# A change to a kernel

A Trainium2 kernel in raw Bass. Each change is traced through the code before it is run; then its result is given, and at the end why.

## The inputs

From the reference program:

~~~python
D_MODEL = 1024
BATCH = 1
SEQ = 512
DEPTH = 1
DEC_BATCH = 1
DEC_SEQ = 1024
PAST_LEN = 128
H_RET = 8
DK_RET = 64
DV_RET = 64
RET_CHUNK = 128
H_MLA = 4
MLA_Q_RANK = 256
MLA_KV_RANK = 128
MLA_NOPE = 128
MLA_ROPE = 64
MLA_V = 128
Q_BLOCK = 128
ROPE_BASE = 10000.0
D_MIX = H_RET * DV_RET + H_MLA * MLA_V
D_IN = 2 * H_RET * DK_RET + 2 * H_RET * DV_RET + MLA_Q_RANK + MLA_KV_RANK + MLA_ROPE
N_GROUPS = 4
EXPERTS_PER_GROUP = 8
N_EXPERTS = N_GROUPS * EXPERTS_PER_GROUP
TOP_K = 2
D_EXPERT = 512
MOE_BLOCK = 128
EPS = 1e-6
kernel_name = 'hymba_retnet_mla_hmoe_encoder'
_drawn_inputs = setup_inputs
def setup_inputs(seed: int = 0) -> dict:
    key = jax.random.key(seed)
    ks = jax.random.split(key, 20)
    f32 = jnp.float32
    nrm = lambda k, shape, scale: jax.random.normal(k, shape, f32) * scale
    base_decay = -(5.0 + jnp.arange(H_RET, dtype=f32)) * math.log(2.0)
    return {
        'x_prompt': nrm(ks[0], (BATCH, SEQ, D_MODEL), 1.0),
        'x_sample': nrm(ks[1], (DEC_BATCH, DEC_SEQ, D_MODEL), 1.0),
        'g_mix': 1.0 + nrm(ks[2], (DEPTH, D_MODEL), 0.01),
        'w_in': nrm(ks[3], (DEPTH, D_MODEL, D_IN), D_MODEL ** -0.5),
        'ret_log_decay': base_decay[None, None, :] + nrm(ks[4], (DEPTH, 2, H_RET), 0.1),
        'ret_gn_g': 1.0 + nrm(ks[5], (DEPTH, H_RET * DV_RET), 0.01),
        'mla_q_norm_g': 1.0 + nrm(ks[6], (DEPTH, MLA_Q_RANK), 0.01),
        'w_q_up': nrm(ks[7], (DEPTH, MLA_Q_RANK, H_MLA * (MLA_NOPE + MLA_ROPE)), MLA_Q_RANK ** -0.5),
        'mla_kv_norm_g': 1.0 + nrm(ks[8], (DEPTH, MLA_KV_RANK), 0.01),
        'w_kv_up': nrm(ks[9], (DEPTH, MLA_KV_RANK, H_MLA * (MLA_NOPE + MLA_V)), MLA_KV_RANK ** -0.5),
        'w_out': nrm(ks[10], (DEPTH, D_MIX, D_MODEL), D_MIX ** -0.5),
        'g_ffn': 1.0 + nrm(ks[11], (DEPTH, D_MODEL), 0.01),
        'w_router_group': nrm(ks[12], (DEPTH, D_MODEL, N_GROUPS), D_MODEL ** -0.5),
        'w_router_expert': nrm(ks[13], (DEPTH, D_MODEL, N_EXPERTS), D_MODEL ** -0.5),
        'w_exp_gate': nrm(ks[14], (DEPTH, N_EXPERTS, D_MODEL, D_EXPERT), D_MODEL ** -0.5),
        'w_exp_up': nrm(ks[15], (DEPTH, N_EXPERTS, D_MODEL, D_EXPERT), D_MODEL ** -0.5),
        'w_exp_down': nrm(ks[16], (DEPTH, N_EXPERTS, D_EXPERT, D_MODEL), D_EXPERT ** -0.5),
        'g_final': 1.0 + nrm(ks[17], (D_MODEL,), 0.01),
    }
def setup_inputs(seed=0):
    import zlib
    import numpy as np
    out = dict(_drawn_inputs(seed))
    spreads = {}
    factors = {'g_mix': 3.03,
     'ret_gn_g': 5.763,
     'mla_q_norm_g': 8.0,
     'mla_kv_norm_g': 7.256,
     'g_ffn': 3.097,
     'g_final': 5.744}
    for name, (base, spread) in spreads.items():
        noise = np.random.default_rng([zlib.crc32(name.encode()), seed]).standard_normal(out[name].shape)
        drawn = base * np.exp(spread * noise) if base else spread * noise
        out[name] = __import__('jax').numpy.asarray(drawn.astype(out[name].dtype))
    for name, factor in factors.items():
        out[name] = (out[name] * factor).astype(out[name].dtype)
    return out
~~~

## The kernel

This version passes the check below. Parts that the changes do not touch are left out, as marked.

~~~python
from contextlib import ExitStack
import numpy as np
import concourse.bass as bass
from concourse import mybir
F32 = mybir.dt.float32
F32R = mybir.dt.float32r
BF16 = mybir.dt.bfloat16
I32 = mybir.dt.int32
U32 = mybir.dt.uint32
ALU = mybir.AluOpType
ACT = mybir.ActivationFunctionType
AX = mybir.AxisListType
P = 128
D = 1024
KD = D // P
SEQS = ((0, 4), (4, 8))
TILES = 12
TOK = TILES * P
HR, DR = 8, 64
# ... lines 20 to 27 left out
class Steps:
    def __init__(self, eng, sem, per):
        self.eng, self.sem, self.per, self.base, self.n = eng, sem, per, 0, 0
    def begin(self, i):
        self.base, self.n = i * self.per, 0
    def end(self):
        assert self.n == self.per, (self.n, self.per)
    def done(self, ins):
# ... lines 36 to 43 left out
    for half in (0, 1):
        body(0, half, False)
    with eng.Fori(1, tiles // 2 - 1) as r:
        for half in (0, 1):
            body(r, half, False)
    for half in (0, 1):
        body(tiles // 2 - 1, half, half == 1)
def settle_waits(eng, tick):
    eng.sem_inc(tick, 1)
def three_passes(pe, out, st_hi, st_lo, mv_hi, mv_lo, first, last):
    pe.matmul(out, st_hi, mv_hi, start=first, stop=False)
    pe.matmul(out, st_hi, mv_lo, start=False, stop=False)
    return pe.matmul(out, st_lo, mv_hi, start=False, stop=last)
def phase_sems(nc, ctx):
    sems = []
    def clear():
# ... lines 60 to 66 left out
def phase_project(nc, x_all, w_in, g_mix, g_q, g_kv, rope, ident_d, log_decay, gn_g, dist_d, index_d, span_d, mid, mixT):
    with ExitStack() as ctx:
        def sb(name, shape, dt=F32):
            return ctx.enter_context(nc.sbuf_tensor("a_" + name, shape, dt))
        sems = phase_sems(nc, ctx)
        def sem(name):
            return phase_sem(nc, sems, "a_" + name)
        N = TILES
        NST = 6
        HW = DR // 2
        w_hi, w_lo = sb("w_hi", [P, 3, KD, 512], F32R), sb("w_lo", [P, 3, KD, 512], F32R)
        x_sb = sb("x_sb", [P, 2, D])
        xT_hi, xT_lo = sb("xT_hi", [P, 2, D], F32R), sb("xT_lo", [P, 2, D], F32R)
        late = sb("late", [P, NST, 512])
# ... lines 81 to 90 left out
        ident = sb("ident", [P, P])
# ... lines 92 to 101 left out
        gate = [late[:, i] for i in range(2)]
# ... lines 103 to 122 left out
        s_whi, s_wlo = sem("whi"), sem("wlo")
        s_x = [sem("x0"), sem("x1")]
        s_xt, s_hi, s_lo = sem("xt"), sem("hi"), sem("lo")
# ... lines 126 to 138 left out
        s_pg, s_gate, s_gate2 = sem("pg"), sem("gate"), sem("gate2")
# ... lines 140 to 144 left out
        for first, tiles in SEQS:
# ... lines 146 to 156 left out
        def _(sp):
# ... lines 158 to 163 left out
            def load_w(m):
                k, cols, _, _, raw = piece(m)
# ... lines 166 to 219 left out
        def _(pool):
            nc.gpsimd.memset(eps[:], EPS).then_inc(s_eps, 1)
            w_v = w_in.rearrange("(p k) n -> p k n", k=KD)
            for m in range(2 * KD, 5 * KD):
                k, cols, _, _, raw = piece(m)
# ... lines 225 to 248 left out
        def _(pe):
# ... lines 250 to 258 left out
            def project(g, n, out, ks):
                w = COLS[g][1]
                for k in ks:
                    if n == (0 if g in (V, K) else N):
                        pe.wait_ge(s_wlo, g * KD + k + 1)
                    rows = slice(k * P, (k + 1) * P)
# ... lines 265 to 282 left out
            def scores(t, odd):
# ... lines 284 to 292 left out
                rows = slice(odd * DR, (odd + 1) * DR)
                for pair in range(HR // 2):
                    cols = slice(pair * P, (pair + 1) * P)
# ... lines 296 to 563 left out
        def _(dve):
            def lo_of_x(n):
                for b in range(2):
                    cols = slice(b * 512, (b + 1) * 512)
# ... lines 568 to 623 left out
            def scan(t, part):
# ... lines 625 to 627 left out
                for i in due:
                    _, rows, a, b = scan_steps[i]
# ... lines 630 to 784 left out
W_QN, W_KT, W_VT, W_QR, W_CAT = 0, 1024, 1536, 2048, 2560
def phase_latent(nc, mid, w_cat, w_out, rope, ident_d, mixT, w_fold):
    SCALE = float(NOPE + ROPE) ** -0.5
    BLK = TILES // 4
    with ExitStack() as ctx:
        def sb(name, shape, dt=F32):
            return ctx.enter_context(nc.sbuf_tensor("c_" + name, shape, dt))
        sems = phase_sems(nc, ctx)
        def sem(name):
            return phase_sem(nc, sems, "c_" + name)
        ident = sb("ident", [P, P])
        angles = sb("angles", [P, TILES, 2, DR])
        work = sb("work", [P, 4096])
        w_hi, w_lo = sb("w_hi", [P, W_CAT], F32R), sb("w_lo", [P, W_CAT], F32R)
# ... lines 799 to 806 left out
        nmax, total, share = (sb(n, [P, 2]) for n in ("nmax", "total", "share"))
# ... lines 808 to 822 left out
        s_whi, s_wlo, s_ohi, s_olo = sem("whi"), sem("wlo"), sem("ohi"), sem("olo")
# ... lines 824 to 830 left out
        s_s, s_peak, s_exp, s_share, s_pn = sem("s"), sem("peak"), sem("exp"), sem("share"), sem("pn")
# ... lines 832 to 836 left out
        NU = len(units)
        halves = [SEQS[s][1] // 4 for s, _, _, _ in units]
        done = [sum(halves[:u]) for u in range(NU + 1)]
# ... lines 840 to 873 left out
        def _(pe):
# ... lines 875 to 892 left out
            def queries(b):
                pe.wait_ge(s_mlo, 2)
                cols = slice(b * 512, (b + 1) * 512)
# ... lines 896 to 904 left out
            def rotary(n):
                pe.wait_ge(s_wlo, 2)
                pe.wait_ge(s_vhi if n % 2 == 0 else s_vlo, n // 2 + 1)
                for j in range(2):
                    for k in range(2):
                        cols = slice((2 * n + j) * P, (2 * n + j + 1) * P)
# ... lines 911 to 928 left out
            def fold(h):
# ... lines 930 to 933 left out
                rows = slice(W_VT + h * P, W_VT + (h + 1) * P)
                for c in range(2):
                    cols = slice(c * 512, (c + 1) * 512)
# ... lines 937 to 961 left out
            def scores(u):
                s, h, b, j = units[u]
                first, tiles = SEQS[s]
# ... lines 965 to 988 left out
            def weigh(g):
                s, h, b = groups[g]
                first, tiles = SEQS[s]
# ... lines 992 to 1010 left out
        def _(act):
            act.wait_ge(s_w, 16)
            nc.scalar.copy(w_hi[:, 0:W_VT], w_raw[:, 0:W_VT]).then_inc(s_whi, 1)
            def split_tile(t):
                act.wait_ge(s_ct[t % 3], 16 * (t // 3 + 1))
                cols = slice(t * P, (t + 1) * P)
                x3 = stage[t % 3].rearrange("p (k i) -> p k i", k=4)
                nc.scalar.copy(cq_hi[:, :, cols], x3[:, 0:2, :])
                nc.scalar.copy(key_hi[:, :, cols], x3[:, 2:4, :]).then_inc(s_chi, 1)
# ... lines 1020 to 1023 left out
            def take_values(b):
                act.wait_ge(s_v, 2 * b + 1)
                nc.scalar.copy(v_hi[:, 4 * b:4 * b + 4, :].rearrange("p t d -> p (t d)"), po[:]).then_inc(s_vhi, 1)
# ... lines 1027 to 1042 left out
            def split_out(h):
# ... lines 1044 to 1048 left out
                nc.scalar.copy(w_hi[:, 0:1024], o_raw[h % 2]).then_inc(s_ohi, 1)
# ... lines 1050 to 1059 left out
            nc.scalar.activation(w_hi[:, W_QR:W_CAT], w_raw[:, W_QR:W_CAT], ACT.Copy, scale=SCALE).then_inc(s_whi, 1)
# ... lines 1061 to 1107 left out
            def take_hi(u):
                g, j = u // 4, u % 4
                for i, c in enumerate(banks(u)):
                    act.wait_ge(s_pt, done[u] + i + 1)
# ... lines 1112 to 1116 left out
            def take_out(g):
# ... lines 1118 to 1122 left out
                nc.scalar.copy(oT[:, g % 2, :], po[:]).then_inc(s_oev, 1)
# ... lines 1124 to 1132 left out
        def _(dve):
            nc.vector.memset(key_lo[DR:P, 1, :].bitcast(F32), 0.0).then_inc(s_zero, 1)
            dve.wait_ge(s_whi, 1)
            nc.vector.tensor_tensor(w_lo[:, 0:W_VT], w_raw[:, 0:W_VT], w_hi[:, 0:W_VT].bitcast(F32),
                                    ALU.subtract).then_inc(s_wlo, 1)
            def split_tile(t):
                dve.wait_ge(s_chi, t + 1)
                cols = slice(t * P, (t + 1) * P)
# ... lines 1141 to 1145 left out
                nc.vector.tensor_tensor(key_lo[0:DR, 1, cols], x3[0:DR, 3, :], key_hi[0:DR, 1, cols].bitcast(F32),
                                        ALU.subtract).then_inc(s_clo, 1)
            def take_m(c):
                cols = slice(c * 512, (c + 1) * 512)
                dve.wait_ge(s_mhi, c + 1)
                nc.vector.scalar_tensor_tensor(out=m_lo[:, cols], in0=pt[:, cols], scalar=SCALE,
                                               in1=m_hi[:, cols].bitcast(F32), op0=ALU.mult,
                                               op1=ALU.subtract).then_inc(s_mlo, 1)
# ... lines 1154 to 1157 left out
            def take_queries(b):
                for h in range(HM):
                    cols = slice(b * 512, (b + 1) * 512)
                    dve.wait_ge(s_qhi, HM * b + h + 1)
                    nc.vector.tensor_tensor(q_lo[:, h, cols], ps[h // 2][:, (h % 2) * 512:(h % 2 + 1) * 512],
                                            q_hi[:, h, cols].bitcast(F32), ALU.subtract).then_inc(s_qlo, 1)
# ... lines 1164 to 1180 left out
            def rot_lo(n):
                dve.wait_ge(s_rhi, n + 1)
                hi, lo = (rot[:, n % 2, :, :, a * DR:(a + 1) * DR] for a in range(2))
                nc.vector.tensor_tensor(lo, lo, hi, ALU.subtract).then_inc(s_rlo, 1)
            def split_out(h):
                dve.wait_ge(s_ohi, h + 1)
                nc.vector.tensor_tensor(w_lo[:, 0:1024], o_raw[h % 2], w_hi[:, 0:1024].bitcast(F32),
                                        ALU.subtract).then_inc(s_olo, 1)
# ... lines 1189 to 1194 left out
            nc.vector.scalar_tensor_tensor(out=w_lo[:, W_QR:W_CAT], in0=w_raw[:, W_QR:W_CAT], scalar=SCALE,
                                           in1=w_hi[:, W_QR:W_CAT].bitcast(F32), op0=ALU.mult,
                                           op1=ALU.subtract).then_inc(s_wlo, 1)
# ... lines 1198 to 1234 left out
            def normalize(u):
# ... lines 1236 to 1238 left out
                nc.vector.reciprocal(share[:, one], total[:, one]).then_inc(s_share, 1)
                dve.wait_ge(s_share, u + 1)
                if u >= 2:
                    dve.wait_ge(s_pt, done[u - 1])
                nc.vector.tensor_scalar(pn_sb[u % 2][:, 0:S], p_sb[u % 2][:, 0:S], share[:, one], None,
                                        ALU.mult).then_inc(s_pn, 1)
            def take_lo(u):
                j = u % 4
                for i, c in enumerate(banks(u)):
                    dve.wait_ge(s_phi, done[u] + i + 1)
                    nc.vector.tensor_tensor(pT3_lo[:, 4 * i:4 * i + 4, j * P:(j + 1) * P],
                                            pt[:, c * 512:(c + 1) * 512].rearrange("p (k i) -> p k i", k=4),
                                            pT3_hi[:, 4 * i:4 * i + 4, j * P:(j + 1) * P].bitcast(F32),
                                            ALU.subtract).then_inc(s_plo, 1)
# ... lines 1253 to 1261 left out
NE, NG, EPG = 32, 4, 8
FE = 512
ROWS = TILES * P
MORE = 2 * ROWS // (P + 1)
AHEAD = 5
NBLK = NE + MORE + AHEAD
NEVER = 1.0e30
NOWHERE = 1 << 20
def phase_mix(nc, mixT, x_all, w_out, w_fold, g_ffn, w_rg, w_re, ident_d, route_d, blocks_d, x_mid, h_rows, table,
              gates, blocks, n_pairs, s_tick, s_tock, raw, s_raw0, w_exp, shares):
    with ExitStack() as ctx:
        def sb(name, shape, dt=F32):
            return ctx.enter_context(nc.sbuf_tensor("d_" + name, shape, dt))
        sems = phase_sems(nc, ctx)
        def sem(name):
            return phase_sem(nc, sems, "d_" + name)
        ident = sb("ident", [P, P])
        route = sb("route", [P, 2 * NE + 2 * P])
        e_id, e_grp = route[:, 0:NE], route[:, NE:2 * NE]
        before, ones = route[:, 2 * NE:2 * NE + P], route[:, 2 * NE + P:]
        stage = sb("stage", [P, 3, D])
        w_hi, w_lo = sb("w_hi", [P, KD, D], F32R), sb("w_lo", [P, KD, D], F32R)
# ... lines 1284 to 1288 left out
        x2, h_sb, hT = sb("x2", [P, 2, D]), sb("h_sb", [P, 2, D]), sb("hT", [P, D])
# ... lines 1290 to 1308 left out
        who, gone, base = (sb(n, [P, MORE + AHEAD]) for n in ("who", "gone", "base"))
# ... lines 1310 to 1312 left out
        pp = ctx.enter_context(nc.psum_tensor("d_pp", [P, 512], F32))
        s_const, s_init, s_zero = sem("const"), sem("init"), sem("zero")
        s_raw = [sem(f"raw{i}") for i in range(3)]
        s_whi, s_wlo = sem("whi"), sem("wlo")
        s_in, s_xr = ([sem(f"{n}{i}") for i in range(2)] for n in ("in", "xr"))
        s_mhi, s_mlo, s_po, s_x2, s_sq, s_root, s_rstd, s_h = (
            sem(n) for n in ("mhi", "mlo", "po", "x2", "sq", "root", "rstd", "h"))
        s_ht, s_htev, s_r, s_rev, s_hot, s_pp, s_spot = (sem(n) for n in ("ht", "htev", "r", "rev", "hot", "pp", "spot"))
# ... lines 1321 to 1326 left out
        def _(sp):
            sp.dma_start(ident[:], ident_d).then_inc(s_const, 16)
# ... lines 1329 to 1332 left out
            sp.dma_start(blocks[:].rearrange("p a n -> p (a n)"), blocks_d).then_inc(s_const, 16)
# ... lines 1334 to 1336 left out
            for k in range(KD):
                if k >= 3:
                    sp.wait_ge(s_wlo, k - 2)
# ... lines 1340 to 1357 left out
        def _(pool):
# ... lines 1359 to 1370 left out
            pool.dma_start(table.rearrange("(p n) a -> p (n a)", p=P), empty[:]).then_inc(s_tab[1], 16)
            pool.dma_start(x_mid[TILES], x_all[0]).then_inc(s_spare, 16)
            pool.wait_ge(s_tab[1], 16)
            def tile(r, half, last):
                t = 2 * r + half
                pool.wait_ge(s_x2, t + 1)
                settle_waits(pool, s_tick)
                pool.dma_start(x_mid[t], x2[:, half, :]).then_inc(s_keep[half], 16)
                pool.wait_ge(s_h, t + 1)
                settle_waits(pool, s_tick)
                pool.dma_start(h_rows[t], h_sb[:, half, :]).then_inc(s_keep[half], 16)
                if not (isinstance(t, int) and t == 0):
                    enter(t - 1, 1 - half)
            def enter(t, half):
                pool.wait_ge(s_spot, t + 1)
                settle_waits(pool, s_tick)
                for c in range(2):
                    pool.indirect_dma_start(out=table, out_offset=bass.IndirectOffsetOnAxis(
                        ap=spot_i[:, half, c:c + 1], axis=0), in_=entry[:, half, c, :],
                        in_offset=None).then_inc(s_tab[half], 16)
# ... lines 1391 to 1393 left out
            settle_waits(pool, s_tick)
# ... lines 1395 to 1401 left out
        def _(pe):
            pe.wait_ge(s_const, 96)
            def project(t, half):
                pe.wait_ge(s_mlo, t + 1)
                pe.wait_ge(s_x2, t - 1 if not isinstance(t, int) else max(0, t - 1))
                for b in range(2):
                    for k in range(KD):
                        if isinstance(t, int) and t == 0 and b == 0:
                            pe.wait_ge(s_wlo, k + 1)
                        rows = slice(k * P, (k + 1) * P)
# ... lines 1412 to 1416 left out
            def place_in_queue(t):
                pe.wait_ge(s_hot, t + 1)
                pe.matmul(pp[:, 0:NE], before, hot[:, 2, :], start=True, stop=False)
                pe.matmul(pp[:, 0:NE], ones, seen[:], start=False, stop=True).then_inc(s_pp, 1)
            def tile(r, half, last):
# ... lines 1422 to 1424 left out
                pe.wait_ge(s_h, t + 1)
                pe.wait_ge(s_htev, 2 * t)
                for b in range(2):
# ... lines 1428 to 1430 left out
                    ins.then_inc(s_ht, 1)
# ... lines 1432 to 1442 left out
            pe.matmul(pp[:, 0:NE], ones, seen[:], start=True, stop=True).then_inc(s_count, 1)
        @block.scalar
        def _(act):
            def split(t, r, half):
                act.wait_ge(s_in[half], 16 * (r + 1))
                act.wait_ge(s_po, t - 1 if not isinstance(t, int) else max(0, t - 1))
                nc.scalar.copy(mT_hi[:, half, :], mx[:, half, :]).then_inc(s_mhi, 1)
            split(0, 0, 0)
            for k in range(KD):
                act.wait_ge(s_raw[k % 3], 16 * (k // 3 + 1))
                nc.scalar.copy(w_hi[:, k, :], stage[:, k % 3, :]).then_inc(s_whi, 1)
            split(1, 0, 1)
            act.wait_ge(s_init, 1)
            def tile(r, half, last):
# ... lines 1457 to 1464 left out
                for b in range(2):
                    act.wait_ge(s_ht, 2 * t + b + 1)
                    act.wait_ge(s_r, t)
                    nc.scalar.copy(hT[:, b * 512:(b + 1) * 512], pt[:, b * 512:(b + 1) * 512]).then_inc(s_htev, 1)
# ... lines 1469 to 1473 left out
        def _(dve):
# ... lines 1475 to 1478 left out
            def split(t, half):
                dve.wait_ge(s_mhi, t + 1)
                nc.vector.tensor_tensor(mT_lo[:, half, :], mx[:, half, :], mT_hi[:, half, :].bitcast(F32),
                                        ALU.subtract).then_inc(s_mlo, 1)
            split(0, 0)
            for k in range(KD):
                dve.wait_ge(s_whi, k + 1)
                nc.vector.tensor_tensor(w_lo[:, k, :], stage[:, k % 3, :], w_hi[:, k, :].bitcast(F32),
                                        ALU.subtract).then_inc(s_wlo, 1)
# ... lines 1488 to 1490 left out
            def queue(t, half, again):
# ... lines 1492 to 1499 left out
                queue_steps.chain(nc.vector.scalar_tensor_tensor(out=spot[:], in0=ef[:], scalar=float(ROWS),
# ... lines 1501 to 1508 left out
            def tile(r, half, last):
# ... lines 1510 to 1518 left out
                nc.vector.scalar_tensor_tensor(out=h_sb[:, half, :], in0=x2[:, half, :], scalar=rstd[:, 0:1],
                                               in1=g_row[:], op0=ALU.mult, op1=ALU.mult).then_inc(s_h, 1)
                if not (isinstance(r, int) and r == TILES // 2 - 1):
                    split(t + 2, half)
                if not (isinstance(t, int) and t == 0):
                    queue(t - 1, 1 - half, not (isinstance(t, int) and t == 1))
# ... lines 1525 to 1527 left out
                settle_waits(dve, s_tock)
                steps.chain(nc.vector.max(g8max[:], g8[:]))
                settle_waits(dve, s_tock)
# ... lines 1531 to 1533 left out
                nc.vector.tensor_tensor(lem[:], pr[:, NG:NG + NE], mask[:], ALU.mult).then_inc(s_rev, 1)
                dve.wait_ge(s_rev, t + 1)
                steps.chain(nc.vector.tensor_scalar(pen[:], mask[:], 1.0, NEVER, ALU.subtract, ALU.mult))
                steps.chain(nc.vector.tensor_tensor(lem[:], lem[:], pen[:], ALU.add))
                settle_waits(dve, s_tock)
                steps.chain(nc.vector.max(e8[:], lem[:]))
                settle_waits(dve, s_tock)
# ... lines 1541 to 1555 left out
            nc.vector.tensor_tensor(gx[:], glog[:], gm[:].unsqueeze(2).broadcast_to([P, TILES, NG]), ALU.subtract)
            nc.vector.tensor_tensor(gd[:], elog[:, :, 1], elog[:, :, 0], ALU.subtract).then_inc(s_gexp, 1)
# ... lines 1558 to 1566 left out
            tail.chain(nc.vector.tensor_scalar(many_i[:], pp[:, 0:NE], 1.0, 1.0, ALU.max, ALU.subtract))
            tail.chain(nc.vector.tensor_scalar(many_i[:], many_i[:], 7, None, ALU.logical_shift_right))
            tail.chain(nc.vector.tensor_copy(many[:], many_i[:]))
            tail.chain(nc.vector.tensor_tensor_scan(incl[:], ones[:, 0:NE], many[:], 0.0, ALU.mult, ALU.add))
            shape = [P, MORE + AHEAD, NE]
            tail.chain(nc.vector.tensor_tensor(upto[:], incl[:].unsqueeze(1).broadcast_to(shape),
                                               step_no[:].unsqueeze(2).broadcast_to(shape), ALU.is_le))
            nc.vector.tensor_reduce(who[:], upto[:], AX.X, ALU.add)
            tail.chain(nc.vector.tensor_tensor(uses[:], upto[:], many[:].unsqueeze(1).broadcast_to(shape), ALU.mult))
            nc.vector.tensor_reduce(gone[:], uses[:], AX.X, ALU.add)
            tail.chain(nc.vector.tensor_scalar(who[:], who[:], float(NE - 1), None, ALU.min))
            tail.chain(nc.vector.tensor_tensor(base[:], step_no[:], gone[:], ALU.subtract))
            tail.chain(nc.vector.tensor_scalar(base[:], base[:], 1.0, float(P), ALU.add, ALU.mult))
            tail.chain(nc.vector.scalar_tensor_tensor(out=base[:], in0=who[:], scalar=float(ROWS), in1=base[:],
                                                      op0=ALU.mult, op1=ALU.add))
            nc.vector.tensor_copy(blocks[:, 0, NE:], who[0:1, :])
            nc.vector.tensor_scalar(blocks[:, 1, NE:], base[0:1, :], float(NE * ROWS - P), None, ALU.min)
            tail.chain(nc.vector.tensor_scalar(many_i[:, 0:1], incl[:, NE - 1:NE], float(NE + 1), None, ALU.add))
            tail.chain(nc.vector.tensor_scalar(many_i[:, 0:1], many_i[:, 0:1], 1, None, ALU.logical_shift_right))
            nc.vector.tensor_copy(n_pairs[:, 0:1], many_i[0:1, 0:1])
            tail.chain(nc.vector.tensor_scalar(n_pairs[:, 1:2], many_i[0:1, 0:1], -1.0, None, ALU.add))
def raw_span(j):
    return slice(2048 * (j % 2), 2048 * (j % 2 + 1))
def phase_experts(nc, w_exp, ident_d, h_rows, table, shares, blocks, n_pairs, s_tick, raw, s_raw, x_mid, g_final,
                  out):
    KF = FE // P
    with ExitStack() as ctx:
        def sb(name, shape, dt=F32):
            return ctx.enter_context(nc.sbuf_tensor("e_" + name, shape, dt))
        sems = phase_sems(nc, ctx)
        def sem(name):
            return phase_sem(nc, sems, "e_" + name)
# ... lines 1599 to 1611 stand in the diff
        x_sum = [raw[:, t // 4, (t % 4) * D:(t % 4 + 1) * D] for t in range(TILES)]
        junk = act_g[:].bitcast(BF16)
        pg, pu = (ctx.enter_context(nc.psum_tensor(f"e_{n}", [P, 512], F32)) for n in ("pg", "pu"))
        px = ctx.enter_context(nc.psum_tensor("e_px", [P, 1024], F32))
        ph = ctx.enter_context(nc.psum_tensor("e_ph", [P, 512], F32))
        py = ctx.enter_context(nc.psum_tensor("e_py", [P, 1024], F32))
# ... lines 1618 to 1626 stand in the diff
        s_xmid = [sem(f"xmid{j}") for j in range(6)]
        s_sq, s_root, s_rstd, s_out, s_kept = (sem(n) for n in ("sq", "root", "rstd", "out", "kept"))
        block = ctx.enter_context(nc.Block())
        span = raw_span
        def pair_count(eng):
            return eng.value_load(n_pairs[0:1, 0:1], min_val=NE // 2, max_val=(NE + MORE + 1) // 2)
        def each_block(eng, body):
            for half in range(2):
                body(0, half)
            with eng.Fori(1, pair_count(eng)) as r:
                for half in range(2):
                    body(r, half)
        @block.sync
# ... lines 1640 to 1655 stand in the diff
            for j in range(6):
                sp.dma_start(raw[:, j // 2, span(j)].rearrange("p (t n) -> p t n", t=2),
                             x_mid[2 * j:2 * j + 2].rearrange("t p n -> p t n")).then_inc(s_xmid[j], 16)
            for t in range(TILES):
                sp.wait_ge(s_out, t + 1)
                sp.dma_start(out[t], x_sum[t]).then_inc(s_kept, 16)
            sp.wait_ge(s_kept, 16 * TILES)
# ... lines 1663 to 1710 stand in the diff
            def transpose_rows(b, half):
                for j in range(4):
# ... lines 1713 to 1754 stand in the diff
        def _(act):
            def split(j, n):
                act.wait_ge(s_raw[j], 16 * (n + 1))
                free_after(act, j, n)
                nc.scalar.copy(w_hi[:, j // 2, span(j)], raw[:, j // 2, span(j)]).then_inc(s_whi[j], 1)
            def rows_hi(n):
# ... lines 1761 to 1790 stand in the diff
                act.wait_ge(s_rstd, t)
                one = slice(t, t + 1)
                nc.scalar.activation(junk, x_sum[t], ACT.Square, accum_out=ssq[:, one]).then_inc(s_sq, 1)
                act.wait_ge(s_sq, t + 1)
                nc.scalar.activation(root[:, one], ssq[:, one], ACT.Sqrt, bias=eps[:],
                                     scale=1.0 / D).then_inc(s_root, 1)
        @block.vector
        def _(dve):
            def split(j, n):
                dve.wait_ge(s_whi[j], n + 1)
                nc.vector.tensor_tensor(w_lo[:, j // 2, span(j)], raw[:, j // 2, span(j)],
                                        w_hi[:, j // 2, span(j)].bitcast(F32), ALU.subtract).then_inc(s_wlo[j], 1)
            def rows_lo(n):
                for b in range(2):
                    cols = slice(b * 512, (b + 1) * 512)
# ... lines 1806 to 1837 stand in the diff
                dve.wait_ge(s_root, t + 1)
                nc.vector.reciprocal(rstd[:, one], root[:, one]).then_inc(s_rstd, 1)
                dve.wait_ge(s_rstd, t + 1)
                nc.vector.scalar_tensor_tensor(out=x_sum[t], in0=x_sum[t], scalar=rstd[:, one], in1=g_row[:],
                                               op0=ALU.mult, op1=ALU.mult).then_inc(s_out, 1)
def tables():
# ... lines 1844 to 1850 left out
    return {
        "rope": rope.reshape(TILES, P, 2, DR).astype(np.float32),
        "ident": np.eye(P, dtype=np.float32),
# ... lines 1854 to 1857 left out
        "route": np.concatenate([np.broadcast_to(np.arange(NE), (P, NE)),
                                 np.broadcast_to(np.arange(NE) // EPG, (P, NE)),
                                 (j < i), np.ones((P, P))], 1).astype(np.float32),
        "blocks": np.concatenate([np.arange(NE), np.zeros(MORE + AHEAD), np.arange(NE) * ROWS,
                                  np.zeros(MORE + AHEAD)])[None, :].astype(np.int32),
# ... lines 1863 to 1873 left out
def build(nc, d, out):
# ... lines 1875 to 1880 left out
    h_rows = scratch("h_rows", (ROWS, D))
    shares = scratch("shares", (2 * ROWS, 1))
    table = scratch("table", (NE * ROWS, 2), I32)
    with ExitStack() as ctx:
        s_tick, s_tock = (ctx.enter_context(nc.semaphore(n)) for n in ("tick", "tock"))
        phase_project(nc, d["x"], d["w_in"], d["g_mix"], d["g_q"], d["g_kv"], d["rope"], d["ident"], d["log_decay"],
                      d["gn_g"], d["dist"], d["index"], d["spans"], mid, mixT)
        phase_latent(nc, mid, d["w_cat"], d["w_out"], d["rope"], d["ident"], mixT, w_fold)
        gates = ctx.enter_context(nc.sbuf_tensor("gates", [P, TILES, 2], F32))
        blocks = ctx.enter_context(nc.sbuf_tensor("blocks", [1, 2, NBLK], I32))
        n_pairs = ctx.enter_context(nc.sbuf_tensor("n_pairs", [1, 2], I32))
        raw = ctx.enter_context(nc.sbuf_tensor("raw", [P, 3, 4096], F32))
        s_raw = [ctx.enter_context(nc.semaphore(f"raw{j}")) for j in range(6)]
        w_exp = [d[n].rearrange("e (p k) n -> e p (k n)", p=P) for n in ("w_gate", "w_up", "w_down")]
        phase_mix(nc, mixT, d["x"], d["w_out"], w_fold, d["g_ffn"], d["w_rg"], d["w_re"], d["ident"], d["route"],
                  d["blocks"], x_mid, h_rows.rearrange("(t p) n -> t p n", p=P), table, gates, blocks, n_pairs,
                  s_tick, s_tock, raw, s_raw, w_exp, shares)
        phase_experts(nc, w_exp, d["ident"], h_rows, table, shares, blocks, n_pairs, s_tick, raw, s_raw, x_mid,
# ... lines 1899 to 1914 left out
    cut = SEQS[0][1] * P
    return y[:, :cut], y[:, cut:]
~~~

## The check

Each version is built for the chip and then run in the instruction-level simulator with its race detector on. The run must end, and the outputs must be finite and agree with the reference within bounds. A version can fail by a data race, a semaphore race, a deadlock, NaN or inf, wrong values, a read of memory that it has not written, or a refusal by the build. The simulator fills memory that was never written with NaN and refuses most reads of bytes that still belong to an earlier tile.

## Change 1, to the kernel above

~~~diff
--- before.py
+++ after.py
@@ -1599,13 +1599,12 @@
         ident = sb("ident", [P, P])
         w_hi, w_lo = sb("w_hi", [P, 3, 4096], F32R), sb("w_lo", [P, 3, 4096], F32R)
         who = [sb(f"who{i}", [P, 2], I32) for i in range(2)]
-        code = [sb(f"code{i}", [P, 1], I32) for i in range(2)]
+        code = [sb(f"code{i}", [P, 2], I32) for i in range(2)]
         xg = [sb(f"xg{i}", [P, D]) for i in range(2)]
         xT_hi, xT_lo = sb("xT_hi", [P, D], F32R), sb("xT_lo", [P, D], F32R)
         act_g, h_sb = sb("act_g", [P, FE]), sb("h_sb", [P, FE])
         hT_hi, hT_lo = sb("hT_hi", [P, FE], F32R), sb("hT_lo", [P, FE], F32R)
         y_sb = [sb(f"y_sb{i}", [P, D]) for i in range(2)]
-        part = [sb(f"part{i}", [P, 1]) for i in range(2)]
         gate = [sb(f"gate{i}", [P, 1]) for i in range(2)]
         g_row, eps = sb("g_row", [P, D]), sb("eps", [P, 1])
         ssq, root, rstd = sb("ssq", [P, TILES]), sb("root", [P, TILES]), sb("rstd", [P, TILES])
@@ -1618,9 +1617,10 @@
         s_const = sem("const")
         s_whi = [sem(f"whi{j}") for j in range(6)]
         s_wlo = [sem(f"wlo{j}") for j in range(6)]
-        s_code = sem("code")
         s_xt, s_xhi, s_xlo = sem("xt"), sem("xhi"), sem("xlo")
-        s_who, s_xg, s_store = ([sem(f"{n}{i}") for i in range(2)] for n in ("who", "xg", "store"))
+        s_who, s_xg, s_code, s_share, s_store = ([sem(f"{n}{i}") for i in range(2)]
+                                                 for n in ("who", "xg", "code", "share", "store"))
+        s_clear = sem("clear")
         s_gate, s_up, s_silu, s_h, s_ht, s_hhi, s_hlo = (sem(n) for n in ("gate", "up", "silu", "h", "ht", "hhi", "hlo"))
         s_y, s_ya, s_yd = sem("y"), sem("ya"), sem("yd")
         s_eps = sem("eps")
@@ -1640,16 +1640,24 @@
         def _(sp):
             sp.dma_start(ident[:], ident_d).then_inc(s_const, 16)
             sp.dma_start(g_row[:], g_final.partition_broadcast(P)).then_inc(s_const, 16)
-            def load(r, half):
-                n = 2 * r + half
-                if isinstance(r, int) and n == 0:
-                    return
-                e = n if isinstance(r, int) else sp.value_load(blocks[0:1, 0, bass.ds(n, 1)], min_val=0,
-                                                               max_val=NE - 1)
-                for j in range(6):
+            def load(n, e, pieces):
+                for j in pieces:
                     sp.wait_ge(s_wlo[j], n)
                     sp.dma_start(raw[:, j // 2, span(j)], w_exp[j // 2][e][:, span(j)]).then_inc(s_raw[j], 16)
-            each_block(sp, load)
+            def expert(n):
+                return n if isinstance(n, int) else sp.value_load(blocks[0:1, 0, bass.ds(n, 1)], min_val=0,
+                                                                  max_val=NE - 1)
+            def step(r, half):
+                n = 2 * r + half
+                if isinstance(r, int):
+                    if n:
+                        load(n, n, range(4))
+                else:
+                    load(n, expert(n), range(4))
+                    load(n - 1, expert(n - 1), (4, 5))
+            each_block(sp, step)
+            last = sp.value_load(n_pairs[0:1, 1:2], min_val=0, max_val=(NE + MORE + 1) // 2)
+            load(2 * last + 1, expert(2 * last + 1), (4, 5))
             pairs_done = pair_count(sp)
             for half in range(2):
                 sp.wait_ge(s_store[half], 16 * pairs_done)
@@ -1663,48 +1671,57 @@
         @block.gpsimd
         def _(pool):
             x_rows = x_mid.rearrange("t p n -> (t p) n")
-            def gather(n, r, half, base):
+            def start_of(n):
+                if isinstance(n, int):
+                    return n * ROWS
+                return pool.value_load(blocks[0:1, 1, bass.ds(n, 1)], min_val=0, max_val=NE * ROWS - P)
+            def list_rows(half, base):
                 pool.dma_start(who[half][:], table[bass.ds(base, P), :]).then_inc(s_who[half], 16)
+            def gather_rows(r, half):
                 pool.wait_ge(s_who[half], 16 * (r + 1))
-                pool.wait_ge(s_xt, 2 * n - 2 if not (isinstance(r, int) and r == 0) else 0)
                 settle_waits(pool, s_tick)
                 pool.indirect_dma_start(out=xg[half][:], out_offset=None, in_=h_rows,
                                         in_offset=bass.IndirectOffsetOnAxis(ap=who[half][:, 0:1], axis=0),
                                         bounds_check=ROWS - 1, oob_is_err=False).then_inc(s_xg[half], 16)
-                pool.indirect_dma_start(out=part[half][:], out_offset=None, in_=shares,
-                                        in_offset=bass.IndirectOffsetOnAxis(ap=who[half][:, 1:2], axis=0),
-                                        bounds_check=2 * ROWS - 1, oob_is_err=False).then_inc(s_xg[half], 16)
-            for half in range(2):
-                nc.gpsimd.memset(part[half][:], 0.0)
-                nc.gpsimd.memset(xg[half][:], 0.0).then_inc(s_code, 1)
-            pool.wait_ge(s_code, 2)
-            for half in range(2):
-                gather(half, 0, half, half * ROWS)
-            def step(r, half):
-                n = 2 * r + half
-                if isinstance(r, int):
-                    ahead = (n + 2) * ROWS
-                else:
-                    ahead = pool.value_load(blocks[0:1, 1, bass.ds(n + 2, 1)], min_val=0, max_val=NE * ROWS - P)
-                pool.wait_ge(s_xg[half], 32 * (r + 1))
-                pool.wait_ge(s_store[half], 16 * r)
+            def gather_shares(r, half):
+                pool.wait_ge(s_code[half], 16 * (r + 1))
                 settle_waits(pool, s_tick)
-                nc.gpsimd.tensor_copy(code[half][:], who[half][:, 0:1])
-                nc.gpsimd.tensor_copy(gate[half][:], part[half][:]).then_inc(s_code, 1)
-                pool.wait_ge(s_code, n + 3)
-                settle_waits(pool, s_tick)
-                gather(n + 2, r + 1, half, ahead)
+                pool.indirect_dma_start(out=gate[half][:], out_offset=None, in_=shares,
+                                        in_offset=bass.IndirectOffsetOnAxis(ap=code[half][:, 1:2], axis=0),
+                                        bounds_check=2 * ROWS - 1, oob_is_err=False).then_inc(s_share[half], 16)
+            def add_rows(n, half):
                 pool.wait_ge(s_ya, n + 1)
                 pool.wait_ge(s_yd, n + 1)
-                if half:
-                    pool.wait_ge(s_store[0], 16 * (r + 1))
-                else:
-                    pool.wait_ge(s_store[1], 16 * r)
                 settle_waits(pool, s_tick)
                 pool.indirect_dma_start(out=x_rows, out_offset=bass.IndirectOffsetOnAxis(ap=code[half][:, 0:1], axis=0),
                                         in_=y_sb[half][:], in_offset=None, bounds_check=ROWS + P - 1,
                                         oob_is_err=True, compute_op=ALU.add).then_inc(s_store[half], 16)
+            for half in range(2):
+                nc.gpsimd.memset(gate[half][:], 0.0)
+                nc.gpsimd.memset(xg[half][:], 0.0).then_inc(s_clear, 1)
+            pool.wait_ge(s_clear, 2)
+            for half in range(2):
+                list_rows(half, half * ROWS)
+            for half in range(2):
+                gather_rows(0, half)
+            def step(r, half):
+                n = 2 * r + half
+                pool.wait_ge(s_xg[half], 16 * (r + 1))
+                list_rows(half, start_of(n + 2))
+                pool.wait_ge(s_store[half], 16 * r)
+                settle_waits(pool, s_tick)
+                pool.dma_start(code[half][:], table[bass.ds(start_of(n), P), :]).then_inc(s_code[half], 16)
+                pool.wait_ge(s_xt, 2 * n + 2)
+                gather_rows(r + 1, half)
+                gather_shares(r, half)
+                if isinstance(r, int):
+                    if half:
+                        add_rows(0, 0)
+                else:
+                    add_rows(n - 1, 1 - half)
             each_block(pool, step)
+            last = pool.value_load(n_pairs[0:1, 1:2], min_val=0, max_val=(NE + MORE + 1) // 2)
+            add_rows(2 * last + 1, 1)
         @block.tensor
         def _(pe):
             pe.wait_ge(s_const, 32)
@@ -1713,42 +1730,54 @@
                     k = 4 * b + j
                     ins = pe.transpose(px[:, k * P:(k + 1) * P], xg[half][:, k:D:KD], ident[:])
                 ins.then_inc(s_xt, 1)
-            pe.wait_ge(s_xg[0], 32)
-            transpose_rows(0, 0)
-            transpose_rows(1, 0)
-            def step(r, half):
-                n = 2 * r + half
-                pe.wait_ge(s_xlo, 2 * (n + 1))
-                for m, (acc, done) in enumerate(((pg, s_gate), (pu, s_up))):
-                    if m == 0:
-                        pe.wait_ge(s_h, n)
-                    for k in range(KD):
-                        if k % 4 == 0:
-                            pe.wait_ge(s_wlo[2 * m + k // 4], n + 1)
-                        rows, cols = slice(k * P, (k + 1) * P), slice(k * FE, (k + 1) * FE)
-                        ins = three_passes(pe, acc[:], xT_hi[:, rows], xT_lo[:, rows], w_hi[:, m, cols],
-                                           w_lo[:, m, cols], k == 0, k == KD - 1)
-                    ins.then_inc(done, 1)
-                pe.wait_ge(s_xg[1 - half], 32 * (r + half + 1))
-                transpose_rows(0, 1 - half)
-                pe.wait_ge(s_h, n + 1)
-                pe.wait_ge(s_hlo, n)
-                for k in range(KF):
-                    ins = pe.transpose(ph[:, k * P:(k + 1) * P], h_sb[:, k:FE:KF], ident[:])
-                ins.then_inc(s_ht, 1)
-                transpose_rows(1, 1 - half)
-                pe.wait_ge(s_hlo, n + 1)
-                pe.wait_ge(s_ya, n)
-                pe.wait_ge(s_yd, n)
-                for k in range(KF):
+            def take_in(m, acc, n):
+                for k in range(KD):
+                    if k % 4 == 0:
+                        pe.wait_ge(s_wlo[2 * m + k // 4], n + 1)
+                    rows, cols = slice(k * P, (k + 1) * P), slice(k * FE, (k + 1) * FE)
+                    ins = three_passes(pe, acc[:], xT_hi[:, rows], xT_lo[:, rows], w_hi[:, m, cols],
+                                       w_lo[:, m, cols], k == 0, k == KD - 1)
+                return ins
+            def give_out(n, ks):
+                if 0 in ks:
+                    pe.wait_ge(s_hlo, n + 1)
+                    pe.wait_ge(s_ya, n)
+                    pe.wait_ge(s_yd, n)
+                for k in ks:
                     if k % 2 == 0:
                         pe.wait_ge(s_wlo[4 + k // 2], n + 1)
                     for b in range(2):
                         rows, cols = slice(k * P, (k + 1) * P), slice(k * D + b * 512, k * D + (b + 1) * 512)
                         ins = three_passes(pe, py[:, b * 512:(b + 1) * 512], hT_hi[:, rows], hT_lo[:, rows],
                                            w_hi[:, 2, cols], w_lo[:, 2, cols], k == 0, k == KF - 1)
-                ins.then_inc(s_y, 1)
+                return ins
+            def turn_hidden(n):
+                pe.wait_ge(s_h, n + 1)
+                pe.wait_ge(s_hlo, n)
+                for k in range(KF):
+                    ins = pe.transpose(ph[:, k * P:(k + 1) * P], h_sb[:, k:FE:KF], ident[:])
+                ins.then_inc(s_ht, 1)
+            pe.wait_ge(s_xg[0], 16)
+            transpose_rows(0, 0)
+            transpose_rows(1, 0)
+            def step(r, half):
+                n = 2 * r + half
+                pe.wait_ge(s_xlo, 2 * (n + 1))
+                pe.wait_ge(s_h, n)
+                take_in(0, pg, n).then_inc(s_gate, 1)
+                take_in(1, pu, n).then_inc(s_up, 1)
+                pe.wait_ge(s_xg[1 - half], 16 * (r + half + 1))
+                transpose_rows(0, 1 - half)
+                transpose_rows(1, 1 - half)
+                if isinstance(r, int) and n == 0:
+                    turn_hidden(0)
+                else:
+                    give_out(n - 1, (0, 1))
+                    turn_hidden(n)
+                    give_out(n - 1, (2, 3)).then_inc(s_y, 1)
             each_block(pe, step)
+            last = pe.value_load(n_pairs[0:1, 1:2], min_val=0, max_val=(NE + MORE + 1) // 2)
+            give_out(2 * last + 1, range(KF)).then_inc(s_y, 1)
         def free_after(eng, j, n):
             eng.wait_ge((s_gate, s_up, s_y)[j // 2], n)
         @block.scalar
@@ -1761,30 +1790,39 @@
                 for b in range(2):
                     act.wait_ge(s_xt, 2 * n + b + 1)
                     nc.scalar.copy(xT_hi[:, b * 512:(b + 1) * 512], px[:, b * 512:(b + 1) * 512]).then_inc(s_xhi, 1)
-            def take_y(n, half):
+            def take_y(n, r, half):
                 act.wait_ge(s_y, n + 1)
-                act.wait_ge(s_code, n + 3)
+                act.wait_ge(s_share[half], 16 * (r + 1))
+                act.wait_ge(s_store[half], 16 * r)
                 nc.scalar.activation(y_sb[half][:, 0:512], py[:, 0:512], ACT.Copy,
                                      scale=gate[half][:, 0:1]).then_inc(s_ya, 1)
-            rows_hi(0)
+            def late(n, first):
+                split(4, n)
+                split(5, n)
+                act.wait_ge(s_ht, n + 1)
+                if not first:
+                    act.wait_ge(s_y, n)
+                nc.scalar.copy(hT_hi[:], ph[:]).then_inc(s_hhi, 1)
             def step(r, half):
                 n = 2 * r + half
                 split(0, n)
                 split(1, n)
+                rows_hi(n)
                 split(2, n)
                 split(3, n)
-                if not (isinstance(r, int) and n == 0):
-                    take_y(n - 1, 1 - half)
+                if isinstance(r, int):
+                    if n:
+                        late(0, True)
+                else:
+                    take_y(n - 2, r - 1, half)
+                    late(n - 1, False)
                 act.wait_ge(s_gate, n + 1)
                 nc.scalar.activation(act_g[:], pg[:], ACT.Silu).then_inc(s_silu, 1)
-                split(4, n)
-                split(5, n)
-                act.wait_ge(s_ht, n + 1)
-                nc.scalar.copy(hT_hi[:], ph[:]).then_inc(s_hhi, 1)
-                rows_hi(n + 1)
             each_block(act, step)
             last = act.value_load(n_pairs[0:1, 1:2], min_val=0, max_val=(NE + MORE + 1) // 2)
-            take_y(2 * last + 1, 1)
+            take_y(2 * last, last, 0)
+            late(2 * last + 1, False)
+            take_y(2 * last + 1, last, 1)
             act.wait_ge(s_eps, 1)
             for t in range(TILES):
                 act.wait_ge(s_xmid[t // 2], 16)
@@ -1806,32 +1844,43 @@
                     dve.wait_ge(s_xhi, 2 * n + b + 1)
                     nc.vector.tensor_tensor(xT_lo[:, cols], px[:, cols], xT_hi[:, cols].bitcast(F32),
                                             ALU.subtract).then_inc(s_xlo, 1)
-            def take_y(n, half):
+            def take_y(n, r, half):
                 dve.wait_ge(s_y, n + 1)
-                dve.wait_ge(s_code, n + 3)
+                dve.wait_ge(s_share[half], 16 * (r + 1))
+                dve.wait_ge(s_store[half], 16 * r)
                 nc.vector.tensor_scalar(y_sb[half][:, 512:1024], py[:, 512:1024], gate[half][:, 0:1], None,
                                         ALU.mult).then_inc(s_yd, 1)
             nc.vector.memset(eps[:], EPS).then_inc(s_eps, 1)
-            rows_lo(0)
+            def hidden(n):
+                dve.wait_ge(s_silu, n + 1)
+                dve.wait_ge(s_up, n + 1)
+                nc.vector.tensor_tensor(h_sb[:], act_g[:], pu[:], ALU.mult).then_inc(s_h, 1)
+            def late(n):
+                dve.wait_ge(s_hhi, n + 1)
+                nc.vector.tensor_tensor(hT_lo[:], ph[:], hT_hi[:].bitcast(F32), ALU.subtract).then_inc(s_hlo, 1)
+                split(4, n)
+                split(5, n)
             def step(r, half):
                 n = 2 * r + half
                 split(0, n)
                 split(1, n)
+                if not (isinstance(r, int) and n == 0):
+                    hidden(n - 1)
+                rows_lo(n)
                 split(2, n)
                 split(3, n)
-                if not (isinstance(r, int) and n == 0):
-                    take_y(n - 1, 1 - half)
-                split(4, n)
-                dve.wait_ge(s_silu, n + 1)
-                dve.wait_ge(s_up, n + 1)
-                nc.vector.tensor_tensor(h_sb[:], act_g[:], pu[:], ALU.mult).then_inc(s_h, 1)
-                dve.wait_ge(s_hhi, n + 1)
-                nc.vector.tensor_tensor(hT_lo[:], ph[:], hT_hi[:].bitcast(F32), ALU.subtract).then_inc(s_hlo, 1)
-                split(5, n)
-                rows_lo(n + 1)
+                if isinstance(r, int):
+                    if n:
+                        late(0)
+                else:
+                    take_y(n - 2, r - 1, half)
+                    late(n - 1)
             each_block(dve, step)
             last = dve.value_load(n_pairs[0:1, 1:2], min_val=0, max_val=(NE + MORE + 1) // 2)
-            take_y(2 * last + 1, 1)
+            hidden(2 * last + 1)
+            take_y(2 * last, last, 0)
+            late(2 * last + 1)
+            take_y(2 * last + 1, last, 1)
             dve.wait_ge(s_const, 32)
             for t in range(TILES):
                 one = slice(t, t + 1)
~~~

### Trace

1. Diff, in order.
- Buffers: `code` widens to [P, 2], `part` is dropped, and `gate` becomes a DMA target.
- Semaphores: `s_code` and the new `s_share` are per half, and `s_clear` is new.
- sync: pieces 4 and 5 of `raw` load one block late, with a tail.
- gpsimd: `list_rows`, `gather_rows`, `gather_shares` and `add_rows` replace `gather`. The add runs one step late, with a tail. The waits on the other half's `s_store` are gone.
- tensor: `give_out(n-1)` is split around `turn_hidden(n)`, touching `py` and `ph`, with a tail.
- scalar and vector: `take_y(n-2)`, `late(n-1)` and `hidden(n-1)` move, with tails.

2. Weight loads. Trip n=0 loads nothing, and n=1 loads pieces 0..3 of block 1. Trip n=2 loads 0..3 of block 2, then 4,5 of block 1. The tail loads 4,5 of block 2*last+1. Every block gets six pieces, provided block 0 comes from the earlier phase as before. With MORE = 3072//129 = 23, `last` is bounded by 28, so the index 57 stays under NBLK = 60. The wait `s_wlo[j] >= n` frees `raw` after block n-1 is split. No piece is missing.

3. Do the late splits overwrite weights in use? `split(4, n)` calls `free_after`, which waits `s_y >= n`, so blocks 0..n-1 have finished with w_hi[2]. The vector split follows `s_whi`. That closes it.

4. Tensor queue at n=5. It waits s_xlo 12 and s_h 5, runs gate and up, then transposes block 6 into `px`; s_xlo 12 shows that `px` has been read. `give_out(4,(0,1))` waits s_hlo 5 and s_ya, s_yd 4, so `py` of block 3 has been read. `turn_hidden(5)` waits s_h 6 and s_hlo 5, so `ph` of block 4 has been read. Then `give_out(4,(2,3))` raises s_y to 5. Both `give_out` parts for one block address the same two banks, with start only at k=0, and the transposes between them go to `ph`. The accumulation bits survive.

5. Can the engines lock at n=5? `turn_hidden(5)` needs `hidden(5)`, in vector step 6 after splits 0,1 of block 6. Those need scalar step 6, which follows silu(5) in scalar step 5. Scalar step 5 needs take_y(3) (s_y 4, from tensor step 4) and late(4) (s_ht 5, from tensor step 4; s_y 4; raw pieces 4,5 of block 4, loaded in sync step 5 behind s_wlo[3] = 5 from vector step 4). Everything points backwards.

6. First trips. At n=0 the tensor queue runs `turn_hidden(0)`, needing hidden(0) in vector step 1; scalar step 0 gives silu(0). `late(0, True)` in step 1 needs s_ht 1. At n=1, `give_out(0)` needs s_hlo 1 and zero for ya and yd. At n=2, `take_y(0, 0, 0)` needs s_y 1 and s_share[0] 16. The tail runs take_y(2*last), late(2*last+1), take_y(2*last+1), matching the tensor tail. There is no hang here.

7. `act_g`, `h_sb`, `hT`. silu(n) waits s_gate n+1, which lies behind s_h n, so act_g has been read. hidden(n) waits s_up n+1; the Trainium skill states that matmuls complete in program order, so the transposes of block n-1 out of `h_sb` are done. `hT_hi` waits `s_y >= n`. All three buffers are free when rewritten.

8. Gather buffers. In pool step n=4 (r=2, half 0), s_xg[0] >= 48 shows block 4's rows have landed, so `who[0]` may be reloaded. `s_xt >= 10` shows block 4 is transposed, so `xg[0]` may be refilled for block 6. `s_store[0] >= 32` shows blocks 0 and 2 are stored, so `code[0]` and `gate[0]` are free; that store followed s_ya and s_yd. `code` is filled before `gather_shares` waits s_code[0] 48. The memsets of `gate` and `xg` precede the s_clear wait. Skipped rows of `gate` keep finite old values.

9. Does the pool wait on something that needs the pool? `add_rows(3)` in step 4 waits ya 4, from take_y(3) in scalar step 5. That step needs rows_hi(5), whose rows the pool gathered in step 3, and s_share[1] for block 3, also issued in step 3. No cycle.

10. `list_rows` in a step has a wait and no `settle_waits`, whereas other pool DMAs have one. The body only shows a semaphore increment; the wait itself precedes the DMA on the same queue. Nothing printed makes this a fault.

11. Are the accumulating adds into `x_rows` ordered against each other? The removed lines were `pool.wait_ge(s_store[0], 16 * (r + 1))` and `pool.wait_ge(s_store[1], 16 * r)`. In the new loop, step m waits `s_store[half] >= 16 * r`, hence block m-2's add, before issuing `add_rows(m-1)`. Step 2 waits s_store[0] 16 (add 0), then issues add 1; step 3 waits s_store[1] 16 (add 1), then issues add 2. So each add inside the loop is ordered after its predecessor.

12. Now the tail, taking last = 15. Pool step 31 waits s_store[1] >= 240, which covers block 29, then issues `add_rows(30, 0)`, raising s_store[0] from 240 toward 256. After the loop come `value_load` and `add_rows(31, 1)`, which waits s_ya 32 and s_yd 32 only. Could those carry the missing order? take_y(31) waits s_y 32, s_share[1] 256 and s_store[1] 240 on both engines. take_y(30) waits s_store[0] 240, which is block 28. None waits s_store[0] 256. The first wait for that value is on the sync queue before the final loads, after both adds. `settle_waits` waits for no DMA.

13. Do the two adds share bytes? Both write x_mid through `code[:, 0]`. Consecutive blocks can belong to different experts, and a token has TOP_K = 2, so a row can be in both. The bound `ROWS + P - 1` together with x_mid[TILES] indicates spare rows for padding, which two partly filled blocks would share; the fill of `empty` is left out. The Trainium skill says DMAs on one queue are not ordered, that an accumulate reads then writes with nothing holding the bytes, and that the semaphore must be awaited. Work on block 31 normally separates the adds in time, so simulated values may still be right, but no edge orders them.

14. Forecast. The tail add is the one access found without a closing wait, and it is unordered on every schedule. The loop, PSUM and weight buffers close. The remaining doubt is whether the detector compares two indirect accumulates on one queue. A data race on x_mid between the last two adds is expected.

Verdict before the run: it fails with a data race (chance of passing: 36 in 100).

### Result

The version failed with a data race.

~~~text
RaceCondition: Single-core race (core 0)
READ(s_x_mid) without proper synchronization with prior op WRITE(s_x_mid) that updates e_store0 to 256, but this READ only waited on e_store0 >= 240 since its last clear or decrement (40 increments before that are not counted). Both are SDMA packets (numbered per (queue, engine) ring, over the whole run, in the order their producers registered them): prior is packet #249 on SWDGE queue 0 (qPoolDynamic) engine 1; current is packet #250 on SWDGE queue 0 (qPoolDynamic) engine 0: different SDMA engines of one queue, and nothing but a waited semaphore orders packets across engines. Remedy: wait the [cut]
Prior Instruction I-9637 :  PL DMACopy out=[dt.float32@s_x_mid_set:[[1024, 1664], [1, 1024]]] in=[dt.float32@e_y_sb0_set:[[1024, 128], [1, 1024]], dt.int32@e_code0_set:[[2, 128], [1, 1]], R[Pool_val_1663_9635]] queue=qPoolDynamic mode=Copy oob_is_err=True cce_op=AluOpType.add single_packet=False ant_dge_precooked=False  update:S[e_store0]+=16
Current Instruction I-9658 :  PL DMACopy out=[dt.float32@s_x_mid_set:[[1024, 1664], [1, 1024]]] in=[dt.float32@e_y_sb1_set:[[1024, 128], [1, 1024]], dt.int32@e_code1_set:[[2, 128], [1, 1]], R[Pool_val_1663_9656]] queue=qPoolDynamic mode=Copy oob_is_err=True cce_op=AluOpType.add single_packet=False ant_dge_precooked=False  update:S[e_store1]+=16
~~~

## Trying a fix

Step 12 found this: prior I-9637, reading `e_code0`, is the last half-0 add and raises `e_store0` to 256; current I-9658, reading `e_code1`, is the tail's `add_rows(2 * last + 1, 1)`, covered only to 240. The tail must wait for `16 * (last + 1)`. The message's remedy is cut.

~~~diff
--- before.py
+++ after.py
@@ -1722,4 +1722,5 @@
             each_block(pool, step)
             last = pool.value_load(n_pairs[0:1, 1:2], min_val=0, max_val=(NE + MORE + 1) // 2)
+            pool.wait_ge(s_store[0], 16 * (last + 1))
             add_rows(2 * last + 1, 1)
         @block.tensor
~~~

The new wait asks for the full count of the half-0 adds, 256 when `last` is 15, and no add to `s_store[0]` follows it. The add of block `2 * last` was issued in the final trip, so the wait can end without the tail add. Inside the loop each add already follows its predecessor's full count. The remaining risk is a fault in the final loads that the first race hid, which looks small. Chance of passing: 88 in 100.

The patched version passed the check.

The pass confirms that a wait for the last half-0 add closes the reported race and that no fault behind it is reported. The added line cures the fault: it supplies the one missing order and gives up only the overlap of the last two adds. The rest of the change stays, and no other printed place needs the same wait. The patched version was not run on a chip.

## Why change 1 failed

The deciding rule is in the Trainium skill's page on DMA: the same queue or engine does not order a DMA's reads and writes after an earlier DMA's writes, a waited completion semaphore does, and an accumulate reads its destination and writes it later, so a write in between is lost. Before the change, `pool.wait_ge(s_store[0], 16 * (r + 1))` in the last half-1 step ordered the final pair. A chip could lose an addition where both blocks name one row (not run).

The trace in hindsight. The forecast was right. Step 12 decided it, and step 13 gave the matching rule for accumulates.

One phrase in step 12 is false: the first wait for 256 is not "after both adds". The sync queue's `sp.wait_ge(s_store[half], 16 * pairs_done)` for half 0 is met by block 30's add alone; only the half-1 wait covers block 31.

Step 13 partly guessed that padding rows are shared, from `ROWS + P - 1`, with the fill of `empty` left out. The result settles step 14's doubt: the checker does compare two indirect accumulates on one queue. The patched version's pass supports steps 4 to 9 and 11, in the simulator only.

To carry over. When DMAs that may touch the same bytes, such as accumulating ones, move to another step or out of the loop, check which completion wait orders each one after its predecessor, and work out the tail's count separately. The tail needs its own wait where no earlier wait already covers that count.
